# A change to a kernel

A Trainium2 kernel in raw Bass. Each change is traced through the code before it is run; then its result is given, and at the end why.

## The inputs

From the reference program:

~~~python
D_MODEL = 1024
BATCH = 1
SEQ = 128
DEPTH = 1
DEC_BATCH = 1
DEC_SEQ = 256
PAST_LEN = 128
GRID_W = 64
FOURIER_WIDTH = D_MODEL
N_FOURIER_GROUPS = 8
FOURIER_GROUP_DIM = FOURIER_WIDTH // N_FOURIER_GROUPS
N_RET_HEADS = D_MODEL // 256
RET_HEAD_DIM = 128
RET_WIDTH = N_RET_HEADS * RET_HEAD_DIM
CHUNK = 128
IN_WIDTH = FOURIER_WIDTH + 4 * RET_WIDTH + 2 * D_MODEL
N_EXPERTS = 64
N_EXPERT_GROUPS = 8
TOPK_GROUPS = 4
TOP_K = 8
EXPERT_DIM = 256
SHARED_DIM = 256
ROUTED_SCALE = 2.5
ROPE_BASE = 10000.0
EPS = 1e-6
kernel_name = 'hybrid_fnet_retention_moe_diffusion_step'
_drawn_inputs = setup_inputs
def setup_inputs(seed: int = 0) -> dict:
    key = jax.random.key(seed)
    ks = jax.random.split(key, 32)
    f32 = jnp.float32
    n = lambda i, shape, s: jax.random.normal(ks[i], shape, f32) * s
    gam = 1.0 - 2.0 ** (-5.0 - jnp.arange(N_RET_HEADS, dtype=f32))
    decay0 = jnp.log(gam) - jnp.log1p(-gam)
    st_shape = (DEC_BATCH, DEPTH, N_RET_HEADS, RET_HEAD_DIM, RET_HEAD_DIM)
    return {
        'x_prompt': n(0, (BATCH, SEQ, D_MODEL), 1.0),
        'x_sample': n(1, (DEC_BATCH, DEC_SEQ, D_MODEL), 1.0),
        'state_ret_fwd': n(2, st_shape, 0.5),
        'state_ret_bwd': n(3, st_shape, 0.5),
        'c': n(4, (DEC_BATCH, D_MODEL), 1.0),
        'c_ctx': n(5, (D_MODEL,), 1.0),
        'w_ada': n(6, (DEPTH, D_MODEL, 6 * D_MODEL), 0.5 * D_MODEL ** -0.5),
        'b_ada': n(7, (DEPTH, 6 * D_MODEL), 0.02),
        'norm1_g': 1.0 + n(8, (DEPTH, D_MODEL), 0.01),
        'norm2_g': 1.0 + n(9, (DEPTH, D_MODEL), 0.01),
        'w_in': n(10, (DEPTH, D_MODEL, IN_WIDTH), D_MODEL ** -0.5),
        'ret_decay_fwd': decay0[None] + n(11, (DEPTH, N_RET_HEADS), 0.01),
        'ret_decay_bwd': decay0[None] + n(12, (DEPTH, N_RET_HEADS), 0.01),
        'ret_gn_g': 1.0 + n(13, (DEPTH, RET_WIDTH), 0.01),
        'w_four_out': n(14, (DEPTH, FOURIER_WIDTH, D_MODEL), FOURIER_WIDTH ** -0.5),
        'w_ret_out': n(15, (DEPTH, RET_WIDTH, D_MODEL), RET_WIDTH ** -0.5),
        'w_out': n(16, (DEPTH, D_MODEL, D_MODEL), D_MODEL ** -0.5),
        'w_router': n(17, (DEPTH, D_MODEL, N_EXPERTS), D_MODEL ** -0.5),
        'router_bias': n(18, (DEPTH, N_EXPERTS), 0.01),
        'w_exp_gate': n(19, (DEPTH, N_EXPERTS, D_MODEL, EXPERT_DIM), D_MODEL ** -0.5),
        'w_exp_up': n(20, (DEPTH, N_EXPERTS, D_MODEL, EXPERT_DIM), D_MODEL ** -0.5),
        'w_exp_down': n(21, (DEPTH, N_EXPERTS, EXPERT_DIM, D_MODEL), EXPERT_DIM ** -0.5),
        'w_shared_gate': n(22, (DEPTH, D_MODEL, SHARED_DIM), D_MODEL ** -0.5),
        'w_shared_up': n(23, (DEPTH, D_MODEL, SHARED_DIM), D_MODEL ** -0.5),
        'w_shared_down': n(24, (DEPTH, SHARED_DIM, D_MODEL), SHARED_DIM ** -0.5),
        'final_norm_g': 1.0 + n(25, (D_MODEL,), 0.01),
    }
def setup_inputs(seed=0):
    import zlib
    import numpy as np
    out = dict(_drawn_inputs(seed))
    spreads = {}
    factors = {'state_ret_fwd': 5.785,
     'state_ret_bwd': 4.86,
     'norm1_g': 5.297,
     'norm2_g': 3.075,
     'ret_gn_g': 6.639,
     'final_norm_g': 5.604}
    for name, (base, spread) in spreads.items():
        noise = np.random.default_rng([zlib.crc32(name.encode()), seed]).standard_normal(out[name].shape)
        drawn = base * np.exp(spread * noise) if base else spread * noise
        out[name] = __import__('jax').numpy.asarray(drawn.astype(out[name].dtype))
    for name, factor in factors.items():
        out[name] = (out[name] * factor).astype(out[name].dtype)
    return out
~~~

## The kernel

This version passes the check below. Parts that the changes do not touch are left out, as marked.

~~~python
import numpy as np
import concourse.bass as bass
from concourse import mybir
from concourse.alu_op_type import AluOpType as ALU
from contextlib import ExitStack
F32 = mybir.dt.float32
BF16 = mybir.dt.bfloat16
I32 = mybir.dt.int32
ACT = mybir.ActivationFunctionType
AX = mybir.AxisListType
P = 128
D = 1024
KC = D // P
CTX, LAT = 128, 256
T = CTX + LAT
TT = T // P
H = 4
RW = H * P
G = 8
# ... lines 20 to 39 left out
NOVER = (T - SLOTS) // FSLOTS
KEEP = 4
ROW = D + E
BANKS = 8
def constants():
    a = np.arange
    parts = {}
    parts["ident"] = np.eye(P)
# ... lines 48 to 50 left out
    n = (CTX * P) ** -0.5
# ... lines 52 to 68 left out
    parts["token"] = np.tile(a(T)[None] - T, (P, 1))
# ... lines 70 to 72 left out
    cols = [p + 1, p + 1 + P, LAT - p, LAT - P - p, CTX - 1 - p, p,
            p % SLOTS + 1, p % FSLOTS + 1, p, p % 32 == 0, p % 32 == 1, 0 * p + 1,
            *[np.where(p // FSLOTS % 2 == h, p % FSLOTS + 1, 1e6) for h in range(2)]]
    parts["cols"] = np.stack([np.asarray(c, float) for c in cols], 1)
    at, out, n = {}, [], 0
    for k in ["ident", "cols"] + [k for k in parts if k not in ("ident", "cols")]:
# ... lines 79 to 81 left out
        out.append(v.astype(np.float32))
    return np.concatenate(out, 1), at
def distances():
    delta = np.arange(3 * P)[None] - P - np.arange(P)[:, None]
    return np.concatenate([np.maximum(delta, 0), np.maximum(-delta, 0)], 1).astype(np.float32)
# ... lines 87 to 103 stand in the diff
        if g > 0:
            out.append((f"pos{g - 1}", "A"))
    for n, eng, sums in (("q", "V", "g1"), ("k", "V", "sc2"), ("v", "A", "sh2"), ("sw", "A", None)):
        out.extend((f"{n}{t}", eng) for t in range(TT))
        if sums:
            out.extend((f"{sums}{j}", "V") for j in range(2))
    for t in range(TT):
        out.extend([(f"qT{t}", "A"), (f"kT{t}", "V")])
    out.extend([("state0", "A"), ("state1", "A"), ("sc_ctx", "V")])
    out.extend((f"sc_lat{h}", "V") for h in range(H))
    out.append(("o0", "V"))
    for t in (1, 2):
        out.extend([(f"o{t}", "V"), (f"cross_f{t}", "V"), (f"cross_b{t}", "V")])
    for m in range(KC):
        out.extend([(f"gf{m}", "A"), (f"fo{m}", "V")])
        if m % 4 == 3:
            out.append((f"g2{m // 4}", "V"))
    out.extend((f"retT{t}", "V") for t in range(TT))
    for m in range(KC):
        out.extend([(f"gr{m}", "A"), (f"ro{m}", "V")])
    def turned(t):
        return [(f"h2T{t}0", "A"), (f"h2T{t}1", "V")]
    def back(t):
        return [(f"back{t}0", "A"), (f"back{t}1", "V")]
    out.extend((f"mix{t}{n}", "V") for t in range(2) for n in range(2))
    out.extend(turned(0) + [("mix20", "V")] + turned(1) + back(0) + [("logitsT0", "A"), ("mix21", "V")])
    out.extend(back(1) + [("logitsT1", "A"), ("logits0", "A"), ("logits1", "A")] + turned(2))
    out.extend([("sgu0", "S"), ("logitsT2", "A"), ("sgu1", "S"), ("logits2", "A")] + back(2) + [("sgu2", "S")])
    out.extend([("rank", "V"), ("count", "V"), ("shT0", "A"), ("rankT", "A"), ("shT1", "A"), ("slots0", "V"), ("slots1", "V"),
                ("start", "V"), ("shT2", "A"), ("sd00", "V"), ("sd01", "V"), ("items", "V"), ("shift", "V"), ("sd10", "V"),
                ("rank_f", "V"), ("expert_f", "V"), ("sd11", "V"), ("tokens0a", "A"), ("tokens0b", "A"), ("sd20", "V"), ("sd21", "V")])
    return out
TILES = psum_tiles()
TILE_AT = {name: n for n, (name, _) in enumerate(TILES)}
TURN = {}
for _n, (_name, _eng) in enumerate(TILES):
# ... lines 140 to 146 stand in the diff
    y_prompt, y_sample, new_f, new_b = outs
    ctx = ExitStack()
    with ctx:
        def sb(name, shape, dt=F32):
            return ctx.enter_context(nc.sbuf_tensor(name, shape, dt))
        ring = sb("ring", [P, NSLOT * EXPERT])
        C = sb("consts_sb", [P, NCONST])
        x = sb("x", [P, TT, D])
        hT = sb("hT", [P, KC, T])
        U = sb("U", [P, 3072])
        Fm = sb("Fm", [P, 3072])
        VG = sb("VG", [P, 3072])
        QK = sb("QK", [P, 3072])
# ... lines 160 to 162 left out
        AB = sb("AB", [P, 2, 768])
        work = sb("work", [P, 1024])
        small = sb("small", [P, 320])
# ... lines 166 to 175 left out
        ps = [ctx.enter_context(nc.psum_tensor(f"bank{i}", [P, 512], F32)) for i in range(BANKS)]
        mod_rows = nc.dram_tensor("mod_rows", [4, 2, D], F32, kind="Internal").ap()
        h2_rows = nc.dram_tensor("h2_rows", [T, ROW], F32, kind="Internal").ap()
        sems = {}
        def sem(name):
            if name not in sems:
                sems[name] = ctx.enter_context(nc.semaphore(name))
            return sems[name]
        def const(name, rows=P):
            a, b = CONST_AT[name]
            return C[0:rows, a:b]
        ident = const("ident")
        cols = const("cols")
        uT = U[:, :].rearrange("p (g t) -> p g t", g=G)
        q_nat = U[:, 0:1536].rearrange("p (t n) -> p t n", t=TT)
        k_nat = U[:, 1536:3072].rearrange("p (t n) -> p t n", t=TT)
        sc_sb = U[:, 0:2560].rearrange("p (h n) -> p h n", h=5)
        mergedT = uT
        fmixT = Fm[:, :].rearrange("p (g t) -> p g t", g=G)
        v_nat = VG[:, 0:1536].rearrange("p (t n) -> p t n", t=TT)
        g_nat = VG[:, 1536:3072].rearrange("p (t n) -> p t n", t=TT)
        qT = QK[:, 0:1536].rearrange("p (h t) -> p h t", h=H)
        kT = QK[:, 1536:3072].rearrange("p (h t) -> p h t", h=H)
        retT = qT
        kw = AB[:, :, 0:512]
        lg = small[:, 0:8]
        pw = small[:, 8:32].rearrange("p (c h) -> p c h", c=6)
        ssq = small[:, 32:35]
        rstd = small[:, 35:38]
        dec = small[:, 40:48]
        gn_col = small[:, 48:52]
        s8 = small[:, 56:136].rearrange("p (n c) -> p n c", c=8)
        hst = small[:, 136:184].rearrange("p (n c) -> p n c", c=4)
        AB1 = AB[:, :, :].rearrange("p a b -> p (a b)")
        scale_col = small[:, 184:200].rearrange("p (k c) -> p k c", c=2)
        shift_col = small[:, 200:216].rearrange("p (k c) -> p k c", c=2)
# ... lines 212 to 218 stand in the diff
        scale_in2 = small[:, 280:288]
        shift_in2 = small[:, 288:296]
        diag_2 = work[:, 512:512 + T].rearrange("p (t q) -> p t q", t=TT)
        def rows_of(buf, at):
            return buf[:, at:at + 2048].rearrange("p (c n) -> p c n", c=2)
        DTf = DT[:, :, :].rearrange("p h n -> p (h n)")
        S0f = S0[:, :, :, :].rearrange("p a h e -> p (a h e)")
        wr = DTf[:, 1024:1536].rearrange("p (k e) -> p k e", k=KC)
        dist = MB[:, 0:768]
# ... lines 228 to 234 stand in the diff
            "sc2": (8, AB1[0:2, 0:1024], None),
            "sh2": (6, work[0:2, 0:1024], None),
            "g2": (10, AB1[0:2, 0:1024], QK[0:2, 2048:3072]),
        }
        MOD_AT = {"g1": 0, "sc2": 1, "sh2": 2, "g2": 3}
        g1_rows = rows_of(VG, 0)
        g2_rows = rows_of(U, 0)
        HN = [VG[:, 0:1024], VG[:, 1024:2048], VG[:, 2048:3072]]
        sg_w = Fm[:, 0:2048].rearrange("p (k f) -> p k f", k=KC)
        su_w = QK[:, 1024:3072].rearrange("p (k f) -> p k f", k=KC)
        sd_w = [Fm[:, 2048:3072], QK[:, 0:1024]]
        hTf = hT[:, :, :].rearrange("p k t -> p (k t)")
        y_sum = hTf.rearrange("p (t n d) -> p t n d", t=TT, n=2)
        xg = [VG[:, 1920:1920 + ROW], QK[:, 0:ROW]]
        xT = QK[:, 2048:3072].rearrange("p (k s) -> p k s", k=KC)
# ... lines 250 to 252 left out
        picked = VG[:, 768:768 + T]
        slotT = VG[:, 1152:1152 + KEEP * T // 2].bitcast(BF16).rearrange("p (n t) -> p n t", n=KEEP)
        slotT_next = U[:, 2624:2624 + T].bitcast(BF16).rearrange("p (h t) -> p h t", h=2)
        slotT_half = MB[:, 0:2 * T].bitcast(BF16).rearrange("p (n t) -> p n t", n=DUOS + 1)
        expert_of = S0f[:, E:E * (DUOS + 1)].rearrange("p (n e) -> p n e", n=DUOS)
        expert_next = VG[:, 1920 + ROW:1920 + ROW + E]
        y_hi = Fm[:, 0:512].bitcast(BF16)
        y_mid = Fm[:, 512:1024].bitcast(BF16)
        y_lo = Fm[:, 1024:1536].bitcast(BF16)
        y_rest = Fm[:, 1536:2560]
        s_silu = AB1[:, 0:256]
        s_hid = [AB1[:, 256:512], AB1[:, 512:768], AB1[:, 768:1024]]
        fin_g = AB1[:, 0:1024]
# ... lines 266 to 270 left out
        rankT = U[0:E, 2048:2048 + T]
        rankT_bf = U[0:E, 2048 + T:2048 + T + T // 2].bitcast(BF16)
        rank_f = MB[:, 768:768 + T // 2].bitcast(BF16)
        expert_f = S0f[:, 0:E]
        logitsT = AB1[:, 1024:1024 + T]
        sel_bf = sb("sel_bf", [P, TT, E], BF16)
        bias_row = sb("bias_row", [P, E])
        rg = work[:, :]
# ... lines 279 to 281 left out
        over = rg[0:E, 264:264 + NOVER]
        since, mine, rounds, ahead = [rg[0:E, 280 + n * P:280 + (n + 1) * P] for n in range(4)]
        round_at = rg[0:1, 800:800 + FURTHER]
        tab = DTf[0:1, TT * E:TT * E + 2 * P + 1].bitcast(I32)
# ... lines 286 to 292 stand in the diff
        w_sg = A["w_shared_gate"].rearrange("o (p k) n -> (o p) k n", p=P)
        w_su = A["w_shared_up"].rearrange("o (p k) n -> (o p) k n", p=P)
        w_sd = A["w_shared_down"].rearrange("o (p k) n -> (o p) k n", p=P)
        w_eg = A["w_exp_gate"].rearrange("o e (p k) f -> (o e p) (k f)", p=P)
        w_eu = A["w_exp_up"].rearrange("o e (p k) f -> (o e p) (k f)", p=P)
        w_ed = A["w_exp_down"].rearrange("o e (p j) d -> (o e p) (j d)", p=P)
        b_ada = A["b_ada"]
        def piece(name):
            s = PIECE_AT[name] % NPIECE_SLOTS
            return ring[:, s * PIECE:(s + 1) * PIECE]
        def piece_landed(eng, name):
            n = PIECE_AT[name]
            eng.wait_ge(sem(f"piece_slot{n % NPIECE_SLOTS}"), LANDED[name])
        LANDED, at = {}, [0] * NPIECE_SLOTS
        for n, name in enumerate(PIECES):
# ... lines 308 to 313 left out
        def emptied(eng, name):
            eng.wait_ge(sem(f"emptied_{TILES[TILE_AT[name]][1]}"), TURN[name])
        def computed(eng, name):
            eng.wait_ge(sem("tile_done"), TILE_AT[name] + 1)
        for name in ("tile_done", "emptied_A", "emptied_V", "emptied_S", "emptied_M", "emptied_N"):
# ... lines 319 to 339 left out
        def pieces_done(sp, lo, hi):
            last = len(PIECES)
            slots = range(lo // PIECE, (hi - 1) // PIECE + 1)
            computed(sp, LAST_READ[PIECES[max(n for n in range(last) if n % NPIECE_SLOTS in slots)]])
        @block.sync
        def _(sp):
# ... lines 346 to 349 left out
            sp.dma_start(C[:, 0:NFIRST], consts[:, 0:NFIRST]).then_inc(sem("ident_in"), 16)
            for n, name in enumerate(PIECES):
                if name == "win1":
                    sp.dma_start(C[:, NFIRST:NCONST], consts[:, NFIRST:NCONST]).then_inc(sem("consts_in"), 16)
                dst = piece(name).rearrange("p (k n) -> p k n", k=KC)
                if n >= NPIECE_SLOTS:
                    computed(sp, LAST_READ[PIECES[n - NPIECE_SLOTS]])
# ... lines 357 to 360 left out
                elif name.startswith("win"):
                    i = int(name[3:])
                    sp.dma_start(dst, w_in[:, :, i * 512:(i + 1) * 512]).then_inc(landed, 16)
# ... lines 364 to 369 left out
                else:
                    sp.dma_start(piece(name).rearrange("p (k n) -> p k n", k=H), w_ret).then_inc(landed, 16)
            computed(sp, "fo7")
# ... lines 373 to 383 left out
            computed(sp, "ro7")
# ... lines 385 to 428 left out
        def gather(pool, n, k, landed):
            stand_alone(pool, "pool_passed")
            pool.indirect_dma_start(xg[n], None, h2_rows, bass.IndirectOffsetOnAxis(idx[:, k:k + 1], 0),
                                    bounds_check=T - 1, oob_is_err=False).then_inc(sem(landed), 16)
# ... lines 433 to 441 stand in the diff
            computed(pool, "sh11")
            pool.dma_start(dist, dists).then_inc(sem("dist_in"), 16)
            pool.dma_start(dec[:, 0:4], A["ret_decay_fwd"][0:1, :].broadcast_to([P, H])).then_inc(sem("decay_in"), 16)
            pool.dma_start(dec[:, 4:8], A["ret_decay_bwd"][0:1, :].broadcast_to([P, H])).then_inc(sem("decay_in"), 16)
            pool.dma_start(S0[:, 0, :, :], A["state_ret_fwd"][0, 0].rearrange("h d e -> d h e")).then_inc(sem("state_in"), 16)
            pool.dma_start(S0[:, 1, :, :], A["state_ret_bwd"][0, 0].rearrange("h d e -> d h e")).then_inc(sem("state_in"), 16)
            pool.dma_start(gn_col, A["ret_gn_g"].rearrange("o (h p) -> (o p) h", p=P), allow_slow_non_contiguous=True).then_inc(sem("gn_in"), 16)
            pool.dma_start(bias_row[:, :], A["router_bias"][0:1, :].broadcast_to([P, E])).then_inc(sem("router_in"), 16)
            def bias_row_of(name, i):
                pool.dma_start(SECTION[name][2], b_ada[0:1, i * D:(i + 1) * D].broadcast_to([2, D])).then_inc(sem(f"{name}_bias_in"), 16)
# ... lines 452 to 457 left out
            def load_rows(name, out):
                pool.wait_ge(sem(f"{name}_stored"), 16)
                src = mod_rows[MOD_AT[name], :, :].rearrange("c n -> (c n)").rearrange("(o n) -> o n", o=1).broadcast_to([P, 2 * D])
# ... lines 461 to 467 left out
            emptied(pool, "state1")
            pool.dma_start(new_f[0, 0].rearrange("h d e -> d h e"), state_sb[:, 0, :, :]).then_inc(sem("states_written"), 16)
            pool.dma_start(new_b[0, 0].rearrange("h d e -> d h e"), state_sb[:, 1, :, :]).then_inc(sem("states_written"), 16)
            computed(pool, "sc_lat3")
            bias_row_of("g2", 5)
            emptied(pool, "sc_lat3")
# ... lines 474 to 476 left out
            computed(pool, "retT2")
            load_rows("g1", g1_rows)
            computed(pool, "mix21")
            load_rows("g2", g2_rows)
            for t in range(TT):
                emptied(pool, f"back{t}0")
                emptied(pool, f"back{t}1")
                pool.dma_start(h2_rows[t * P:(t + 1) * P, 0:D], HN[t]).then_inc(sem("h2_written"), 16)
            pool.wait_ge(sem("w_ready"), 2)
            pool.dma_start(h2_rows[:, D:ROW].rearrange("(t p) e -> p t e", p=P), r_w).then_inc(sem("w_written"), 16)
            pool.wait_ge(sem("h2_written"), 16 * TT)
            pool.wait_ge(sem("w_written"), 16)
            for p in range(2):
                pool.wait_ge(sem("slots_ready"), p + 1)
                if p == 1:
                    computed(pool, "sd21")
                gather(pool, p, p, f"gathered{p}")
            computed(pool, "shT2")
            pool.dma_start(fin_g, A["final_norm_g"].rearrange("(o n) -> o n", o=1).broadcast_to([P, D])).then_inc(sem("fin_in"), 16)
            for p in range(2, LAST + 1):
                pool.wait_ge(sem("slots_ready"), p + 1)
                if p == 2:
                    computed(pool, "tokens0b")
# ... lines 500 to 508 left out
        def _(pe):
            mm = nc.tensor.matmul
            turn = [0]
            def bank(name):
                n = TILE_AT[name]
                assert n == turn[0], (name, TILES[turn[0]])
                turn[0] += 1
                if n >= BANKS:
                    before, eng = TILES[n - BANKS]
                    pe.wait_ge(sem(f"emptied_{eng}"), TURN[before])
                return ps[n % BANKS]
            def done(ins):
                ins.then_inc(sem("tile_done"), 1)
            def row_sums(name, i, parts=(0, 1)):
                for j in parts:
                    w = piece(f"ada{i + j}").rearrange("p (k n) -> p k n", k=KC)
                    o = bank(f"{name}{j}")
                    piece_landed(pe, f"ada{i + j}")
                    for k in range(KC):
# ... lines 528 to 571 stand in the diff
                            ins = mm(o[:, n * 256:(n + 1) * 256], uT[:, g, t * P:(t + 1) * P], const("dft_chan"), start=True, stop=True)
                        done(ins)
                if g > 0:
                    gg = g - 1
                    emptied(pe, f"chan{gg}b")
                    a = AB[:, gg % 2, :].rearrange("p (t n) -> p t n", t=TT)
                    o = bank(f"pos{gg}")
                    cctx = const("dft_ctx")
                    clat = const("dft_lat")
                    for s in range(2):
                        mm(o[:, 0:CTX], a[:, 0, s * P:(s + 1) * P], cctx[:, s * P:(s + 1) * P], start=(s == 0), stop=(s == 1))
                    for n in range(4):
                        tc, s = n // 2, n % 2
                        ins = mm(o[:, CTX:T], a[:, 1 + tc, s * P:(s + 1) * P], clat[:, n * LAT:(n + 1) * LAT], start=(n == 0), stop=(n == 3))
                    done(ins)
            for i, (name, sums) in enumerate((("q", "g1"), ("k", "sc2"), ("v", "sh2"), ("sw", None))):
                w = piece(f"win{2 + i}").rearrange("p (k n) -> p k n", k=KC)
                piece_landed(pe, f"win{2 + i}")
                for t in range(TT):
                    o = bank(f"{name}{t}")
                    for k in range(KC):
                        ins = mm(o[:, :], hT[:, k, t * P:(t + 1) * P], w[:, k, :], start=(k == 0), stop=(k == KC - 1))
                    done(ins)
                if sums:
                    row_sums(sums, SECTION[sums][0])
            for t in range(TT):
                for name, nat in (("q", q_nat), ("k", k_nat)):
                    if t:
                        pe.wait_ge(sem(f"{name}_rotated"), t)
                    else:
                        emptied(pe, f"{name}0")
                    o = bank(f"{name}T{t}")
                    for h in range(H):
                        ins = nc.tensor.transpose(o[:, h * P:(h + 1) * P], nat[:, t, h * P:(h + 1) * P], ident)
                    done(ins)
            emptied(pe, "v2")
            for d in range(2):
                pe.wait_ge(sem("kw_ready"), d + 1)
                o = bank(f"state{d}")
                for h in range(H):
                    ins = mm(o[:, h * P:(h + 1) * P], kw[:, d, h * P:(h + 1) * P], v_nat[:, 0, h * P:(h + 1) * P], start=True, stop=True)
                done(ins)
            emptied(pe, "qT2")
            emptied(pe, "kT2")
            o = bank("sc_ctx")
            for h in range(H):
                ins = mm(o[:, h * P:(h + 1) * P], kT[:, h, 0:P], qT[:, h, 0:P], start=True, stop=True)
            done(ins)
            for h in range(H):
                o = bank(f"sc_lat{h}")
                for j in range(2):
                    ins = mm(o[:, j * LAT:(j + 1) * LAT], kT[:, h, (1 + j) * P:(2 + j) * P], qT[:, h, CTX:T], start=True, stop=True)
                done(ins)
            emptied(pe, "sc_ctx")
            o = bank("o0")
            for h in range(H):
                ins = mm(o[:, h * P:(h + 1) * P], sc_sb[:, 4, h * P:(h + 1) * P], v_nat[:, 0, h * P:(h + 1) * P], start=True, stop=True)
            done(ins)
            pe.wait_ge(sem("state_in"), 32)
            for t in (1, 2):
                o = bank(f"o{t}")
                for h in range(H):
                    emptied(pe, f"sc_lat{h}")
                    for j in range(2):
                        ins = mm(o[:, h * P:(h + 1) * P], sc_sb[:, h, j * LAT + (t - 1) * P:j * LAT + t * P],
                                 v_nat[:, 1 + j, h * P:(h + 1) * P], start=(j == 0), stop=(j == 1))
                done(ins)
                for d, name in ((0, "cross_f"), (1, "cross_b")):
                    o = bank(f"{name}{t}")
                    for h in range(H):
                        ins = mm(o[:, h * P:(h + 1) * P], qT[:, h, t * P:(t + 1) * P], S0[:, d, h, :], start=True, stop=True)
                    done(ins)
            emptied(pe, "pos7")
            for m in range(KC):
                i = m // 4
                if m % 4 == 0:
                    piece_landed(pe, f"win{6 + i}")
                    piece_landed(pe, f"four{i}")
# ... lines 650 to 860 left out
            def slots_of_duo(p):
# ... lines 862 to 868 left out
                spread_rows(ps[7], ident, 2 * j, 2, expert_f).then_inc(sem("slots_done"), 1)
# ... lines 870 to 959 left out
        def _(act):
            chain = [0]
            turns = [0]
            def link(ins):
                chain[0] += 1
                ins.then_inc(sem("act_chain"), 1)
                act.wait_ge(sem("act_chain"), chain[0])
            def tile(name):
                act.wait_ge(sem("tile_done"), TILE_AT[name] + 1)
                return ps[TILE_AT[name] % BANKS]
            def emptied_by(ins, name):
                assert TURN[name] == turns[0] + 1, name
                turns[0] += 1
                ins.then_inc(sem("emptied_A"), 1)
            act.wait_ge(sem("cond_in"), 32)
            for c in range(2):
                nc.scalar.activation(condr[:, :, c::2], cond[:, c, :].unsqueeze(2).broadcast_to([P, KC, 16]), ACT.Silu).then_inc(sem("cond_ready"), 1)
            act.wait_ge(sem("x_in"), 32)
            for t in range(TT):
                if t:
                    act.wait_ge(sem("ssq1"), t)
# ... lines 981 to 995 stand in the diff
                emptied_by(nc.scalar.copy(fmixT[:, g, :], o[:, 0:T]), name)
            act.wait_ge(sem("dec_abs"), 1)
            nc.scalar.activation(s8[:, 1, :], s8[:, 0, :], ACT.Exp, scale=-1.0).then_inc(sem("dec_exp"), 1)
            act.wait_ge(sem("dec_u"), 1)
# ... lines 1000 to 1010 left out
            for t in range(TT):
                o = tile(f"qT{t}")
                emptied_by(nc.scalar.mul(qT[:, :, t * P:(t + 1) * P], o[:, :].rearrange("p (h t) -> p h t", h=H), float(P) ** -0.5), f"qT{t}")
# ... lines 1014 to 1019 left out
            for kind in ("gf", "gr"):
                for m in range(KC):
                    n = m + (KC if kind == "gr" else 0)
                    if n >= 2:
                        emptied(act, f"{'fo' if n - 2 < KC else 'ro'}{(n - 2) % KC}")
                    o = tile(f"{kind}{m}")
                    emptied_by(nc.scalar.activation(tmpg[:, m % 2, :], o[:, 0:T], ACT.Sigmoid), f"{kind}{m}")
            def squares(t):
# ... lines 1028 to 1030 left out
                nc.scalar.activation(rstd[:, t:t + 1], rstd[:, t:t + 1], ACT.Sqrt).then_inc(sem("std2"), 1)
            def turned_2(t):
                o = tile(f"h2T{t}0")
                c = 0 if t == 0 else 1
                for k in range(4):
                    ins = nc.scalar.activation(hT[:, k, t * P:(t + 1) * P], o[:, k * P:(k + 1) * P], ACT.Identity,
                                               bias=shift_2[:, c, k:k + 1], scale=scale_2[:, c, k:k + 1])
# ... lines 1038 to 1047 left out
            def shared_silu(t):
                o = tile(f"sgu{t}")
                if t:
                    emptied(act, f"sgu{t - 1}")
# ... lines 1052 to 1077 left out
            nc.scalar.copy(rankT_bf, o[0:E, 0:T]).then_inc(sem("rankT_ready"), 1)
# ... lines 1079 to 1129 left out
            for t in range(TT):
# ... lines 1131 to 1133 left out
                nc.scalar.activation(rstd[:, t:t + 1], rstd[:, t:t + 1], ACT.Sqrt).then_inc(sem("std3"), 1)
        @block.vector
        def _(dve):
            v = nc.vector
            chain = [0]
            turns = [0]
            def link(ins):
                chain[0] += 1
                ins.then_inc(sem("vec_chain"), 1)
                dve.wait_ge(sem("vec_chain"), chain[0])
            def tile(name):
                dve.wait_ge(sem("tile_done"), TILE_AT[name] + 1)
                return ps[TILE_AT[name] % BANKS]
            def emptied_by(ins, name):
                assert TURN[name] == turns[0] + 1, name
                turns[0] += 1
                ins.then_inc(sem("emptied_V"), 1)
            def row_sum(name, parts=(0, 1)):
                _, row, bias = SECTION[name]
                if bias is not None:
                    dve.wait_ge(sem(f"{name}_bias_in"), 16)
                for j in parts:
                    cut = slice(j * 512, (j + 1) * 512)
                    o = tile(f"{name}{j}")
                    if bias is None:
                        link(v.tensor_copy(row[:, cut], o[0:2, :]))
                    else:
                        link(v.tensor_tensor(row[:, cut], o[0:2, :], bias[:, cut], ALU.add))
                    for q in (32, 64):
                        link(v.tensor_tensor(row[:, cut], o[q:q + 2, :], row[:, cut], ALU.add))
                    emptied_by(v.tensor_tensor(row[:, cut], o[96:98, :], row[:, cut], ALU.add), f"{name}{j}")
                    dve.wait_ge(sem("emptied_V"), turns[0])
                    stand_alone(dve, f"{name}_row")
# ... lines 1167 to 1197 stand in the diff
                    dve.wait_ge(sem("tile_done"), TILE_AT[f"pos{g - 2}"] + 1)
                o = tile(f"chan{g}a")
                emptied_by(v.tensor_copy(a[:, 0:512], o[:, :]), f"chan{g}a")
                o = tile(f"chan{g}b")
# ... lines 1202 to 1211 left out
            link(v.reciprocal(s8[:, 6, :], s8[:, 4, :]))
# ... lines 1213 to 1224 left out
            for c in range(6):
                d = 0 if c in (0, 1, 4) else H
                ins = v.tensor_scalar(pw[:, c, :], lg[:, d:d + H], cols[:, c:c + 1], None, ALU.mult)
# ... lines 1228 to 1230 left out
            v.tensor_copy(cbf[:, 0, :], const("before")).then_inc(sem("cbf_ready"), 1)
            v.memset(cbf[:, 1, :], 1.0).then_inc(sem("cbf_ready"), 1)
            v.tensor_copy(ident_bf[:, :], ident[0:E, 0:E]).then_inc(sem("cbf_ready"), 1)
            for name, nat in (("q", q_nat), ("k", k_nat)):
                for t in range(TT):
# ... lines 1236 to 1241 left out
                    cosb = cos.unsqueeze(1).broadcast_to([P, H, P])
                    sin4 = sin.rearrange("p (a b f) -> p a b f", a=2, b=2)
                    src = o[:, :].rearrange("p (h a b f) -> p h a b f", h=H, a=2, b=2)
                    dst = work[:, 0:512].rearrange("p (h a b f) -> p h a b f", h=H, a=2, b=2)
                    for s in range(2):
                        link(v.tensor_tensor(dst[:, :, :, s, :], src[:, :, :, 1 - s, :],
                                             sin4[:, :, s, :].unsqueeze(1).broadcast_to([P, H, 2, 32]), ALU.mult))
                    ins = v.tensor_tensor(work[:, 512:1024].rearrange("p (h n) -> p h n", h=H), o[:, :].rearrange("p (h n) -> p h n", h=H), cosb, ALU.mult)
                    emptied_by(ins, f"{name}{t}")
                    dve.wait_ge(sem("emptied_V"), turns[0])
                    v.tensor_tensor(nat[:, t, :], work[:, 0:512], work[:, 512:1024], ALU.add).then_inc(sem(f"{name}_rotated"), 1)
# ... lines 1253 to 1256 left out
            by_k = lambda a: a.unsqueeze(1).broadcast_to([P, 2, KC])
# ... lines 1258 to 1266 left out
            for d in range(2):
                v.tensor_tensor(kw[:, d, :].rearrange("p (h n) -> p h n", h=H), k_nat[:, 0, :].rearrange("p (h n) -> p h n", h=H),
                                pw[:, 4 + d, :].unsqueeze(2).broadcast_to([P, H, P]), ALU.mult).then_inc(sem("kw_ready"), 1)
# ... lines 1270 to 1279 left out
            for t in range(TT):
# ... lines 1281 to 1286 left out
                dve.wait_ge(sem("emptied_V"), turns[0])
                if t:
                    for d, name in ((0, "cross_f"), (1, "cross_b")):
# ... lines 1290 to 1292 left out
                        dve.wait_ge(sem("emptied_V"), turns[0])
# ... lines 1294 to 1319 left out
            for m in range(KC):
# ... lines 1321 to 1324 left out
                dve.wait_ge(sem("emptied_V"), turns[0])
                v.tensor_tensor(mergedT[:, m, :], mergedT[:, m, :], work[:, 0:T], ALU.add).then_inc(sem("merged"), 1)
                dve.wait_ge(sem("merged"), m + 1)
            def mixed(t, n):
# ... lines 1329 to 1332 left out
                dve.wait_ge(sem("emptied_V"), turns[0])
# ... lines 1334 to 1339 left out
            def norm_2(t):
                dve.wait_ge(sem("ssq2"), t + 1)
                r = rstd[:, t:t + 1]
                v.tensor_scalar(r, ssq[:, t:t + 1], 1.0 / D, EPS, ALU.mult, ALU.add).then_inc(sem("var2"), 1)
                dve.wait_ge(sem("std2"), t + 1)
                link(v.reciprocal(r, r))
                v.tensor_scalar(diag_2[:, t, :], ident, r, None, ALU.mult).then_inc(sem("diag2_ready"), 1)
# ... lines 1347 to 1433 left out
            def picks(p, k, slotT_k, o_rank, slot_col):
                v.tensor_scalar(slotT_k, o_rank, cols[:, slot_col:slot_col + 1], None, ALU.is_equal).then_inc(sem("slot_found"), 1)
# ... lines 1436 to 1438 left out
                v.tensor_scalar(idx[:, k:k + 1], idx_f[:, k:k + 1], float(T), None, ALU.add).then_inc(sem("slots_ready"), 1)
# ... lines 1440 to 1442 left out
            dve.wait_ge(sem("emptied_V"), turns[0])
# ... lines 1444 to 1447 left out
            dve.wait_ge(sem("emptied_V"), turns[0])
# ... lines 1449 to 1459 left out
            dve.wait_ge(sem("emptied_V"), turns[0])
# ... lines 1461 to 1476 left out
            dve.wait_ge(sem("emptied_V"), turns[0])
# ... lines 1478 to 1484 left out
            dve.wait_ge(sem("emptied_V"), turns[0])
# ... lines 1486 to 1493 left out
            dve.wait_ge(sem("emptied_V"), turns[0])
# ... lines 1495 to 1523 left out
            def pair_weights(p):
                dve.wait_ge(sem(f"gathered{p % 2}"), 16 * (p // 2 + 1))
                for n in range(2):
                    half = slice(n * SLOTS, (n + 1) * SLOTS)
                    v.tensor_copy(cw[half, 0:1], xg[p % 2][half, D + 2 * p + n:D + 2 * p + n + 1]).then_inc(sem("weights_ready"), 1)
                dve.wait_ge(sem("weights_ready"), 2 * (p + 1))
            def picks_of_duo(p, k, halves, onehot):
# ... lines 1531 to 1533 left out
                for h in range(2):
                    v.tensor_scalar(halves[h], ps[6][:, 0:T], cols[:, 12 + h:13 + h], None, ALU.is_equal).then_inc(sem("half_found"), 1)
# ... lines 1536 to 1538 left out
            def weights_of_duo(p, b, onehot):
                v.scalar_tensor_tensor(picked[:, 0:E], xg[b][:, D:ROW], 1.0, onehot, ALU.mult, ALU.mult, accum_out=cw[:, 0:1]).then_inc(sem("weights_ready"), 2)
# ... lines 1541 to 1597 left out
            def residual(t):
                cut = slice(t * D, (t + 1) * D)
                link(v.tensor_tensor(work[:, :], hTf[:, cut], gate[t], ALU.mult))
                v.tensor_tensor(x[:, t, :], x[:, t, :], work[:, :], ALU.add).then_inc(sem("x2_ready"), 1)
                dve.wait_ge(sem("x2_ready"), t + 1)
            def final_norm(t):
                dve.wait_ge(sem("ssq3"), t + 1)
                v.tensor_scalar(rstd[:, t:t + 1], ssq[:, t:t + 1], 1.0 / D, EPS, ALU.mult, ALU.add).then_inc(sem("var3"), 1)
                dve.wait_ge(sem("std3"), t + 1)
                link(v.reciprocal(rstd[:, t:t + 1], rstd[:, t:t + 1]))
                v.scalar_tensor_tensor(x[:, t, :], x[:, t, :], rstd[:, t:t + 1], fin_g, ALU.mult, ALU.mult).then_inc(sem("out_ready"), 1)
# ... lines 1609 to 1637 left out
~~~

## The check

Each version is built for the chip and then run in the instruction-level simulator with its race detector on. The run must end, and the outputs must be finite and agree with the reference within bounds. A version can fail by a data race, a semaphore race, a deadlock, NaN or inf, wrong values, a read of memory that it has not written, or a refusal by the build. The simulator fills memory that was never written with NaN and refuses most reads of bytes that still belong to an earlier tile.

## Change 1, to the kernel above

~~~diff
--- before.py
+++ after.py
@@ -87,17 +87,15 @@
 CONST_AT = constants()[1]
 NCONST = max(b for _, b in CONST_AT.values())
 NFIRST = CONST_AT["cols"][1]
-PIECES = ["ada2", "ada3", "ada0", "ada1", "win0", "win1", "win2", "ada4", "ada5", "win3", "ada8", "ada9", "win4", "ada6", "ada7",
+PIECES = ["ada2", "ada3", "win0", "ada0", "ada1", "win1", "win2", "ada4", "ada5", "win3", "ada8", "ada9", "win4", "ada6", "ada7",
           "win5", "win6", "four0", "ada10", "win7", "four1", "ada11", "win8", "win9", "ret", "out0", "out1"]
 PIECE_AT = {name: n for n, name in enumerate(PIECES)}
 def psum_tiles():
     out = []
     h1 = [(f"h1T{k}", "M" if k % 2 else "N") for k in range(KC)]
-    out.extend([("sc10", "V"), ("sc11", "V"), ("sc1_col", "V")])
-    out.extend(h1[0:4])
-    out.extend([("sh10", "V"), ("sh11", "V"), ("sh1_col", "V")])
-    out.extend(h1[4:8])
-    out.extend((f"uf{g}", "A") for g in range(G))
+    out.extend([("cols1", "V"), ("sc10", "V")] + h1 + [("sc1t0", "V"), ("sc11", "V"), ("sc1t1", "V")])
+    out.extend([("uf0", "A"), ("uf1", "A"), ("sh10", "V"), ("sh11", "V"), ("uf2", "A"), ("sh1t0", "V"), ("sh1t1", "V"), ("uf3", "A"),
+                ("ush", "V"), ("uf4", "A"), ("ushT", "V"), ("uf5", "A"), ("uf6", "A"), ("uf7", "A")])
     for g in range(G + 1):
         if g < G:
             out.extend([(f"chan{g}a", "V"), (f"chan{g}b", "V")])
@@ -140,7 +138,7 @@
     TURN[_name] = sum(e == _eng for _, e in TILES[:_n + 1])
 LAST_READ = {f"ada{i}": f"{name}{i % 2}" for name, i0 in (("sh1", 0), ("sc1", 2), ("g1", 4), ("sh2", 6), ("sc2", 8), ("g2", 10))
              for i in (i0, i0 + 1)}
-LAST_READ |= {"win0": "uf3", "win1": "uf7", "win2": "q2", "win3": "k2", "win4": "v2", "win5": "sw2", "win6": "gf3",
+LAST_READ |= {"win0": "ush", "win1": "uf7", "win2": "q2", "win3": "k2", "win4": "v2", "win5": "sw2", "win6": "gf3",
               "four0": "fo3", "win7": "gf7", "four1": "fo7", "win8": "gr3", "win9": "gr7", "ret": "ro7",
               "out0": "mix20", "out1": "mix21"}
 def trunk_kernel(nc, A, outs, consts, dists):
@@ -212,7 +210,12 @@
         gain_in = small[:, 216:224]
         scale_in = small[:, 224:232]
         shift_in = small[:, 232:240]
-        diag = work[:, 0:T].rearrange("p (t q) -> p t q", t=TT)
+        vectors = AB1[0:3 * KC, 0:P]
+        x_hat = U[:, :].rearrange("p (t d) -> p t d", t=TT)
+        hT_scaled = Fm[:, :].rearrange("p (k t) -> p k t", k=KC)
+        shift_rep = AB1[:, 512:768].rearrange("p (k m) -> p k m", k=KC)
+        uf_shift = small[:, 296:304].rearrange("p (g c) -> p g c", c=2)
+        shift_row = QK[:, 2048:2560]
         scale_2 = small[:, 240:256].rearrange("p (c k) -> p c k", c=2)
         shift_2 = small[:, 256:272].rearrange("p (c k) -> p c k", c=2)
         gain_in2 = small[:, 272:280]
@@ -228,7 +231,7 @@
         tmpg = S0f[:, 0:2 * T].rearrange("p (b t) -> p b t", b=2)
         state_sb = MB[:, :].rearrange("p (d h e) -> p d h e", d=2, h=H)
         shT_sb = MB[:, 0:768].rearrange("p (t j q) -> p t j q", t=TT, j=2)
-        row_1 = {"sc1": QK[:, 0:1024], "sh1": U[:, 0:1024]}
+        row_1 = {"sc1": QK[:, 0:1024], "sh1": QK[:, 1024:2048]}
         junk = {1: VG[:, 2048:3072], 2: VG[:, 2048:3072], 3: QK[:, 0:1024]}
         SECTION = {
             "g1": (4, QK[0:2, 0:1024], QK[0:2, 1024:2048]),
@@ -286,7 +289,7 @@
         tab_expert, tab_valid = tab[0:1, 0:P], tab[0:1, P:2 * P]
         tab_rounds = tab[0:1, 2 * P:2 * P + 1]
         w_ada = A["w_ada"].rearrange("o (p k) n -> (o p) k n", p=P)
-        w_in = A["w_in"].rearrange("o (p k) n -> (o p) k n", p=P)
+        w_in = A["w_in"].rearrange("o (k p) n -> (o p) k n", p=P)
         w_four = A["w_four_out"].rearrange("o (k p) n -> (o p) k n", p=P)
         w_out = A["w_out"].rearrange("o (k p) n -> (o p) k n", p=P)
         w_ret = A["w_ret_out"].rearrange("o (k p) n -> (o p) k n", p=P)
@@ -433,9 +436,10 @@
         @block.gpsimd
         def _(pool):
             columns = lambda a: a.rearrange("o (p k) -> (o p) k", p=P)
-            pool.dma_start(gain_in, columns(A["norm1_g"])).then_inc(sem("columns_in"), 16)
-            pool.dma_start(scale_in, columns(b_ada[0:1, D:2 * D])).then_inc(sem("columns_in"), 16)
-            pool.dma_start(shift_in, columns(b_ada[0:1, 0:D])).then_inc(sem("columns_in"), 16)
+            rows = lambda a: a.rearrange("o (k p) -> (o k) p", p=P)
+            pool.dma_start(vectors[0:KC, :], rows(A["norm1_g"])).then_inc(sem("vectors_in"), 16)
+            pool.dma_start(vectors[KC:2 * KC, :], rows(b_ada[0:1, D:2 * D])).then_inc(sem("vectors_in"), 16)
+            pool.dma_start(vectors[2 * KC:3 * KC, :], rows(b_ada[0:1, 0:D])).then_inc(sem("vectors_in"), 16)
             pool.dma_start(gain_in2, columns(A["norm2_g"])).then_inc(sem("columns2_in"), 16)
             pool.dma_start(scale_in2, columns(b_ada[0:1, 4 * D:5 * D])).then_inc(sem("columns2_in"), 16)
             pool.dma_start(shift_in2, columns(b_ada[0:1, 3 * D:4 * D])).then_inc(sem("columns2_in"), 16)
@@ -528,44 +532,69 @@
                         q = k % 4 * 32
                         ins = mm(o[q:q + 32, :], condr[:, k, :], w[:, k, :], start=(k < 4), stop=(k >= KC - 4))
                     done(ins)
-            def column_sums(name):
-                emptied(pe, f"{name}1")
-                o = bank(f"{name}_col")
-                for k in range(KC):
-                    ins = mm(o[:, 2 * k:2 * k + 2], row_1[name][:, k::KC], cols[:, 9:11], start=True, stop=True)
+            def row_turned(name, j):
+                emptied(pe, f"{name}{j}")
+                o = bank(f"{name}t{j}")
+                for k in range(4):
+                    ins = nc.tensor.transpose(o[:, k * P:(k + 1) * P], row_1[name][:, (4 * j + k) * P:(4 * j + k + 1) * P], ident)
                 done(ins)
             def turned_1(k):
                 o = bank(f"h1T{k}")
                 for t in range(TT):
-                    pe.wait_ge(sem("diag_ready"), t + 1)
-                    ins = mm(o[:, t * P:(t + 1) * P], x[:, t, k::KC], diag[:, t, :], start=True, stop=True)
+                    ins = nc.tensor.transpose(o[:, t * P:(t + 1) * P], x_hat[:, t, k * P:(k + 1) * P], ident)
                 done(ins)
+            pe.wait_ge(sem("ident_in"), 16)
+            pe.wait_ge(sem("vectors_in"), 48)
+            done(nc.tensor.transpose(bank("cols1")[:, 0:3 * KC], vectors, ident[0:3 * KC, 0:3 * KC]))
             pe.wait_ge(sem("cond_ready"), 2)
-            row_sums("sc1", 2)
-            pe.wait_ge(sem("ident_in"), 16)
-            column_sums("sc1")
-            for k in range(4):
+            row_sums("sc1", 2, (0,))
+            pe.wait_ge(sem("x_normed_V"), 2)
+            pe.wait_ge(sem("x_normed_A"), 1)
+            for k in range(KC):
                 turned_1(k)
-            row_sums("sh1", 0)
-            column_sums("sh1")
-            for k in range(4, KC):
-                turned_1(k)
-            emptied(pe, "h1T6")
-            emptied(pe, "h1T7")
+            row_turned("sc1", 0)
+            row_sums("sc1", 2, (1,))
+            row_turned("sc1", 1)
             def features(tile, w, m, rhs, kc):
                 o = bank(tile)
                 for k in range(kc):
                     ins = mm(o[:, 0:T], w[:, k, m * P:(m + 1) * P], rhs[:, k, :], start=(k == 0), stop=(k == kc - 1))
                 done(ins)
-            for g in range(G):
-                if g % 4 == 0:
-                    piece_landed(pe, f"win{g // 4}")
-                features(f"uf{g}", piece(f"win{g // 4}").rearrange("p (k n) -> p k n", k=KC), g % 4, hT, KC)
+            win0, win1 = [piece(f"win{i}").rearrange("p (k n) -> p k n", k=KC) for i in range(2)]
+            piece_landed(pe, "win0")
+            pe.wait_ge(sem("scaled_V"), 4)
+            pe.wait_ge(sem("scaled_A"), 4)
+            features("uf0", win0, 0, hT_scaled, KC)
+            features("uf1", win0, 1, hT_scaled, KC)
+            row_sums("sh1", 0)
+            features("uf2", win0, 2, hT_scaled, KC)
+            row_turned("sh1", 0)
+            row_turned("sh1", 1)
+            features("uf3", win0, 3, hT_scaled, KC)
+            pe.wait_ge(sem("shift_ready"), 1)
+            o = bank("ush")
+            for k in range(KC):
+                q = k % 4 * 32
+                ins = mm(o[q:q + 32, :], shift_rep[:, k, :], win0[:, k, :], start=(k < 4), stop=(k >= KC - 4))
+            done(ins)
+            piece_landed(pe, "win1")
+            pe.wait_ge(sem("shifted_V"), 4)
+            pe.wait_ge(sem("shifted_A"), 4)
+            features("uf4", win1, 0, hT, KC)
+            emptied(pe, "ush")
+            o = bank("ushT")
+            for g in range(4):
+                ins = nc.tensor.transpose(o[:, g * P:(g + 1) * P], shift_row[:, g * P:(g + 1) * P], ident)
+            done(ins)
+            for g in range(5, G):
+                features(f"uf{g}", win1, g % 4, hT, KC)
             for g in range(G + 1):
                 if g == 0:
                     pe.wait_ge(sem("consts_in"), 16)
                 if g < G:
                     emptied(pe, f"uf{g}")
+                    if g < 4:
+                        pe.wait_ge(sem("uf_shifted"), g + 1)
                     for tiles, part in (((0, 1), "a"), ((2,), "b")):
                         o = bank(f"chan{g}{part}")
                         for n, t in enumerate(tiles):
@@ -981,15 +1010,29 @@
                 nc.scalar.activation(junk[1], x[:, t, :], ACT.Square, accum_out=ssq[:, t:t + 1]).then_inc(sem("ssq1"), 1)
             act.wait_ge(sem("var1"), 1)
             nc.scalar.activation(rstd, rstd, ACT.Sqrt).then_inc(sem("std1"), 1)
-            emptied(act, "sh1_col")
+            act.wait_ge(sem("rstd1"), 1)
+            nc.scalar.mul(x_hat[:, 2, :], x[:, 2, :], rstd[:, 2:3]).then_inc(sem("x_normed_A"), 1)
+            act.wait_ge(sem("vectors_ready"), 1)
             for k in range(1, KC, 2):
                 o = tile(f"h1T{k}")
-                nc.scalar.activation(hT[:, k, 0:CTX], o[:, 0:CTX], ACT.Identity, bias=shift_col[:, k, 0:1], scale=scale_col[:, k, 0:1])
-                nc.scalar.activation(hT[:, k, CTX:T], o[:, CTX:T], ACT.Identity, bias=shift_col[:, k, 1:2], scale=scale_col[:, k, 1:2]).then_inc(sem("emptied_M"), 1)
-            for g in range(G):
+                nc.scalar.mul(hT_scaled[:, k, :], o[:, 0:T], gain_in[:, k:k + 1]).then_inc(sem("emptied_M"), 1)
+            for k in range(1, KC, 2):
+                act.wait_ge(sem("scale_ready"), k // 4 + 1)
+                act.wait_ge(sem("emptied_M"), k // 2 + 1)
+                nc.scalar.mul(hT_scaled[:, k, 0:CTX], hT_scaled[:, k, 0:CTX], scale_col[:, k, 0:1])
+                nc.scalar.mul(hT_scaled[:, k, CTX:T], hT_scaled[:, k, CTX:T], scale_col[:, k, 1:2]).then_inc(sem("scaled_A"), 1)
+            def features(g):
                 name = f"uf{g}"
                 o = tile(name)
                 emptied_by(nc.scalar.copy(uT[:, g, :], o[:, 0:T]), name)
+            for g in range(3):
+                features(g)
+            act.wait_ge(sem("shift_ready"), 1)
+            for k in range(1, KC, 2):
+                nc.scalar.activation(hT[:, k, 0:CTX], hT_scaled[:, k, 0:CTX], ACT.Identity, bias=shift_col[:, k, 0:1])
+                nc.scalar.activation(hT[:, k, CTX:T], hT_scaled[:, k, CTX:T], ACT.Identity, bias=shift_col[:, k, 1:2]).then_inc(sem("shifted_A"), 1)
+            for g in range(3, G):
+                features(g)
             for g in range(G):
                 name = f"pos{g}"
                 o = tile(name)
@@ -1167,31 +1210,57 @@
             dve.wait_ge(sem("ssq1"), TT)
             v.tensor_scalar(rstd, ssq, 1.0 / D, EPS, ALU.mult, ALU.add).then_inc(sem("var1"), 1)
             dve.wait_ge(sem("std1"), 1)
-            link(v.reciprocal(rstd, rstd))
-            dve.wait_ge(sem("ident_in"), 16)
-            for t in range(TT):
-                v.tensor_scalar(diag[:, t, :], ident, rstd[:, t:t + 1], None, ALU.mult).then_inc(sem("diag_ready"), 1)
-            def row_1_copies(name):
-                for j in range(2):
-                    o = tile(f"{name}{j}")
-                    emptied_by(v.tensor_copy(row_1[name][:, j * 512:(j + 1) * 512], o[:, :]), f"{name}{j}")
-            by_cond = lambda a: a.unsqueeze(2).broadcast_to([P, KC, 2])
-            pair_cols = lambda o: o[:, 0:2 * KC].rearrange("p (k c) -> p k c", c=2)
-            dve.wait_ge(sem("columns_in"), 48)
-            link(v.scalar_tensor_tensor(scale_in, scale_in, 1.0, gain_in, ALU.add, ALU.mult))
-            row_1_copies("sc1")
-            o = tile("sc1_col")
-            emptied_by(v.tensor_tensor(scale_col, pair_cols(o), by_cond(gain_in), ALU.mult), "sc1_col")
+            v.reciprocal(rstd, rstd).then_inc(sem("rstd1"), 1)
+            dve.wait_ge(sem("rstd1"), 1)
+            for t in range(2):
+                v.tensor_scalar(x_hat[:, t, :], x[:, t, :], rstd[:, t:t + 1], None, ALU.mult).then_inc(sem("x_normed_V"), 1)
+            def row_1_copy(name, j):
+                o = tile(f"{name}{j}")
+                emptied_by(v.tensor_copy(row_1[name][:, j * 512:(j + 1) * 512], o[:, :]), f"{name}{j}")
+            def quarters(o, n):
+                return o[:, 0:n * P].rearrange("p (k q r) -> p k r q", k=n, q=4)[:, :, 0:2, :]
+            def columns_of(name, j, out, base):
+                o = tile(f"{name}t{j}")
+                some = slice(4 * j, 4 * j + 4)
+                emptied_by(v.tensor_reduce(out[:, some, :], quarters(o, 4), AX.X, ALU.add), f"{name}t{j}")
+                dve.wait_ge(sem("emptied_V"), turns[0])
+                return v.tensor_tensor(out[:, some, :], out[:, some, :], base[:, some].unsqueeze(2).broadcast_to([P, 4, 2]), ALU.add)
+            o = tile("cols1")
+            emptied_by(v.tensor_copy(small[:, 216:240], o[:, 0:3 * KC]), "cols1")
             dve.wait_ge(sem("emptied_V"), turns[0])
-            link(v.tensor_tensor(scale_col, scale_col, by_cond(scale_in), ALU.add))
-            row_1_copies("sh1")
-            o = tile("sh1_col")
-            emptied_by(v.tensor_tensor(shift_col, pair_cols(o), by_cond(shift_in), ALU.add), "sh1_col")
-            dve.wait_ge(sem("emptied_V"), turns[0])
+            v.tensor_scalar(scale_in, scale_in, 1.0, None, ALU.add).then_inc(sem("vectors_ready"), 1)
+            dve.wait_ge(sem("vectors_ready"), 1)
+            row_1_copy("sc1", 0)
             for k in range(0, KC, 2):
                 o = tile(f"h1T{k}")
-                v.tensor_scalar(hT[:, k, 0:CTX], o[:, 0:CTX], scale_col[:, k, 0:1], shift_col[:, k, 0:1], ALU.mult, ALU.add)
-                v.tensor_scalar(hT[:, k, CTX:T], o[:, CTX:T], scale_col[:, k, 1:2], shift_col[:, k, 1:2], ALU.mult, ALU.add).then_inc(sem("emptied_N"), 1)
+                v.tensor_scalar(hT_scaled[:, k, :], o[:, 0:T], gain_in[:, k:k + 1], None, ALU.mult).then_inc(sem("emptied_N"), 1)
+            def scaled(j):
+                columns_of("sc1", j, scale_col, scale_in).then_inc(sem("scale_ready"), 1)
+                dve.wait_ge(sem("scale_ready"), j + 1)
+                for k in range(4 * j, 4 * j + 4, 2):
+                    dve.wait_ge(sem("emptied_N"), k // 2 + 1)
+                    v.tensor_scalar(hT_scaled[:, k, 0:CTX], hT_scaled[:, k, 0:CTX], scale_col[:, k, 0:1], None, ALU.mult)
+                    v.tensor_scalar(hT_scaled[:, k, CTX:T], hT_scaled[:, k, CTX:T], scale_col[:, k, 1:2], None, ALU.mult).then_inc(sem("scaled_V"), 1)
+            scaled(0)
+            row_1_copy("sc1", 1)
+            scaled(1)
+            row_1_copy("sh1", 0)
+            row_1_copy("sh1", 1)
+            link(columns_of("sh1", 0, shift_col, shift_in))
+            link(columns_of("sh1", 1, shift_col, shift_in))
+            v.tensor_copy(shift_rep.rearrange("p k (r c) -> p k r c", c=2), shift_col.unsqueeze(2).broadcast_to([P, KC, 16, 2])).then_inc(sem("shift_ready"), 1)
+            for k in range(0, KC, 2):
+                v.tensor_scalar(hT[:, k, 0:CTX], hT_scaled[:, k, 0:CTX], shift_col[:, k, 0:1], None, ALU.add)
+                v.tensor_scalar(hT[:, k, CTX:T], hT_scaled[:, k, CTX:T], shift_col[:, k, 1:2], None, ALU.add).then_inc(sem("shifted_V"), 1)
+            o = tile("ush")
+            emptied_by(v.tensor_copy(shift_row, o[:, :]), "ush")
+            o = tile("ushT")
+            emptied_by(v.tensor_reduce(uf_shift, quarters(o, 4), AX.X, ALU.add), "ushT")
+            dve.wait_ge(sem("emptied_V"), turns[0])
+            for g in range(4):
+                emptied(dve, f"uf{g}")
+                v.tensor_scalar(uT[:, g, 0:CTX], uT[:, g, 0:CTX], uf_shift[:, g, 0:1], None, ALU.add)
+                v.tensor_scalar(uT[:, g, CTX:T], uT[:, g, CTX:T], uf_shift[:, g, 1:2], None, ALU.add).then_inc(sem("uf_shifted"), 1)
             for g in range(G):
                 a = AB[:, g % 2, :]
                 if g >= 2:
~~~

### Trace

1. The diff, hunk by hunk.
 - `PIECES` moves `win0` before `ada0`. `psum_tiles` opens with a new order: `cols1`, `sc1t*`, `sh1t*`, `ush`, `ushT`.
 - `LAST_READ["win0"]` becomes `"ush"`.
 - New views: `vectors` (AB1[0:24,0:128]), `x_hat` (U), `hT_scaled` (Fm), `shift_rep` (AB1[:,512:768]), `uf_shift` (small 296:304), `shift_row` (QK 2048:2560). `diag` goes.
 - `row_1["sh1"]` moves from U[:,0:1024] to QK[:,1024:2048].
 - `w_in` rows change from `(p k)` to `(k p)`.
 - Pool loads three row blocks with `vectors_in`; `columns_in` goes.
 - PE uses transposes, `ush` and `ushT`, and waits `x_normed_*`, `scaled_*`, `shifted_*`, `uf_shifted`.
 - ACT normalises x tile 2, handles odd k, and splits the `uf` evacuations.
 - DVE normalises tiles 0 and 1, handles even k, forms the columns, and corrects `uT` groups 0..3.

2. Tile order. The indices are cols1 0, sc10 1, h1T0..7 2..9, sc1t0 10, sc11 11, sc1t1 12, uf0 13, uf1 14, sh10 15, sh11 16, uf2 17, sh1t0 18, sh1t1 19, uf3 20, ush 21, uf4 22, ushT 23, uf5..7 24..26, chan0a 27. PE calls `bank` in exactly that order. DVE's V turns run cols1, sc10, sc1t0, sc11, sc1t1, sh10, sh11, sh1t0, sh1t1, ush, ushT, as the code evacuates them. ACT's A turns are uf0..7. The `TURN` asserts hold.

3. Does slot reuse stall for ever? sc1t0 needs h1T0 emptied, which DVE does after `vectors_ready` and sc10. uf0 needs h1T3 (ACT, no wait on scale). ush needs uf0, and ACT copies uf0..2 before it waits for `shift_ready`. `shift_ready` needs sh1t0 and sh1t1, both issued before ush. uf4 needs `shifted_A` 4, which does not depend on uf3's evacuation. chan0a waits for sh1t1. No cycle appears.

4. Pieces. `win0` is n=2, `ada0` 3, `ada1` 4, `win1` 5. With 3 slots, `win1` waits for ush, which needs only earlier pieces; with more slots it waits for earlier readers or for none. `win0`'s last reader is ush, after uf3.

5. Layout. `x_hat[:, t, k*P:(k+1)*P]` puts feature k*128+p on partition p, matching `w_in` `(k p)`. The vector rows are also `(k p)`, and `w_ada` contracts over cond, so it keeps its order. The cols1 transpose takes [24,128] with a 24×24 identity and gives [128,24], copied onto small 216:240: gain, scale, shift.

6. Column sums. sc10 holds four 32-row quarters; row 32q+m is condition m%2. After transposing, `quarters` takes r=0,1 and reduces over q, giving [P,4,2]. The four `start=True` matmuls go to four different quadrants, and the Trainium skill's PSUM page says groups in different quadrants of one bank are independent. Scale is x̂·gain·(1+b+sum), the old product. ush sums k and k+4 in each quarter, and `uf_shift` is added to groups 0..3 only, while groups 4..7 use shifted hT. The algebra holds.

7. Same-engine dependencies. In-place scaling on ACT waits for `emptied_M` 1,2,3,4 for k=1,3,5,7 and `scale_ready` 1,1,2,2. The later shift reads come after `tile("uf0")`, before which PE waited for `scaled_A` 4. DVE's shift comes after sh1t0, behind PE's wait for `scaled_V` 4. `rstd` is covered by `rstd1`; `uf_shift` by the `emptied_V` wait.

8. Overlays. uT overwrites x_hat only after uf0, when all h1T tiles are done. fmixT overwrites Fm after pos0, later than every `hT_scaled` read. chan0b overwrites `shift_rep` after ush. The removed DVE wait on `ident_in` is covered through cols1, because PE waits for it first.

9. QK[:,1024:2048]: who else writes it? `SECTION["g1"]` is `(4, QK[0:2, 0:1024], QK[0:2, 1024:2048])`, and `bias_row_of` DMAs into `SECTION[name][2]`. So the g1 bias lands on partitions 0 and 1 of the exact columns that now hold the sh1 rows. Before the change those rows were in U, and nothing else printed used this part of QK at that time.

10. When is that DMA ordered? Pool waits `computed(pool, "sh11")`, that is `tile_done` 17, then issues the loads ending in `bias_row`, then defines `bias_row_of`. The call for g1 is in the lines left out (452 to 457 or 461 to 467). Its neighbours on Pool are sh11 before it and `emptied(pool, "state1")` after it. It must precede g1's row sum, since DVE waits for `g1_bias_in` 16. With no later wait, the DMA may write QK[0:2,1024:2048] once sh11 is computed. At that same value DVE starts `row_1_copy("sh1", 1)` into QK[:,1536:2048], and PE then transposes these rows for sh1t0 and sh1t1. No printed wait puts the bias after sh1t1, and none puts it before `row_1_copy("sh1", 0)`.

11. Can an unseen wait close it? A wait for a later tile could stand in those lines. The old code gave no reason for one, since the destination was free; the g2 bias, whose destination was busy, has its printed `computed(pool, "sc_lat3")`. This stays open but leans towards a race. If the bias landed last, the shifts would be wrong too, and if first, the bias would be lost.

12. Other places. The tile count before chan0a grows from 22 to 27, so later tiles move five banks. The routed phase uses fixed `ps[6]` and `ps[7]`, and its entry waits are left out. tokens0a and tokens0b move to banks 2 and 3, sd20 and sd21 to 4 and 5. `nc.scalar.mul` gets a [P,1] operand; the ScalarE page allows a per-partition scale, though the helper's handling is not printed.

13. Weighing. Arithmetic, turns and new handshakes hold. The strongest fault is the unordered g1 bias DMA against the sh1 rows in QK[0:2,1024:2048], first met right after sh11. The moved banks come second. The forecast is a data race, with doubt because the call itself is unseen.

Verdict before the run: it fails with a data race (chance of passing: 36 in 100).

### Result

The version failed with a data race.

~~~text
RaceCondition: Single-core race (core 0)
WRITE(QK) without proper synchronization with prior op READ(QK) which is PE instruction #90, but this WRITE is only synchronized with PE instructions through #81. The current op is SDMA packets on SWDGE queue 0 (qPoolDynamic) engines 0,1 (#13 on engine 0).
Prior Instruction I-1487 :  PE Matmult wait:S[emptied_V]>=3 out=[dt.float32@bank2_set:[[512, 128], [1, 128]]] in=[dt.float32@consts_sb_set:[[2968, 128], [1, 128]], dt.float32@QK_set+1024:[[3072, 128], [1, 128]]] start_tensor_calc=True stop_tensor_calc=True is_transpose=True tile_size=(128, 128) tile_position=(0, 0) 
Current Instruction I-1081 :  PL DMACopy out=[dt.float32@QK_set+1024:[[3072, 2], [1, 1024]]] in=[dt.float32@in_b_ada_set+2048:[[0, 2], [1, 1024]]] queue=qPoolDynamic mode=Copy oob_is_err=True cce_op=AluOpType.bypass single_packet=False ant_dge_precooked=False  update:S[g1_bias_in]+=16
~~~

## Trying a fix

Steps 9 and 10 found it: DMACopy I-1081 writes the g1 bias into QK+1024 while transpose I-1487, PE instruction #90 (sh1t0), reads there; the write is ordered only through #81. Pool's wait must reach sh1t1, the last read of those rows.

~~~diff
--- before.py
+++ after.py
@@ -444,5 +444,5 @@
             pool.dma_start(scale_in2, columns(b_ada[0:1, 4 * D:5 * D])).then_inc(sem("columns2_in"), 16)
             pool.dma_start(shift_in2, columns(b_ada[0:1, 3 * D:4 * D])).then_inc(sem("columns2_in"), 16)
-            computed(pool, "sh11")
+            computed(pool, "sh1t1")
             pool.dma_start(dist, dists).then_inc(sem("dist_in"), 16)
             pool.dma_start(dec[:, 0:4], A["ret_decay_fwd"][0:1, :].broadcast_to([P, H])).then_inc(sem("decay_in"), 16)
~~~

Tile sh1t1 completes after every transpose of the sh1 rows, and those follow both DVE copies, so the bias write comes after all of them. No printed wait before sh1t1 needs a load behind the moved wait, so no cycle appears. The risk left is a second fault that the race hid: the five-tile bank shift in the routed phase, or an unseen user of small[:, 296:304]. A pass is more likely than not. Chance of passing: 77 in 100.

The patched version passed the check.

The pass confirms that the race was Pool's too early wait; a chip was not tried. The patch cures the fault, since the bias write now follows the last transpose of the sh1 rows. It gives up an overlap: `dist`, the decays, the states, `gn_col` and `bias_row` now wait for `sh1t1` too. A `computed(pool, "sh1t1")` just after `bias_row`'s load, before `bias_row_of` is defined, would hold back less (not run).

## Why change 1 failed

The deciding rule comes from the message and the code: a write must be ordered after the earlier reads of the same bytes. The Trainium skill's overview calls unsynced concurrent access to one memory a real hazard. Before the change the sh1 rows lay in `U[:, 0:1024]`, away from the bias, so the early wait did no harm. A chip could lose sh1 row or bias values in partitions 0 and 1 of those `QK` columns (not run). A lost sh1 row value makes a shift wrong.

The trace in hindsight. The forecast was right, by the true cause. Steps 9 and 10 decided it. Step 11 has one false phrase: "If the bias landed last, the shifts would be wrong too". A bias landing after the `sh1t1` transposes harms nothing; to spoil the shifts it must land between an sh1 copy and its transpose.

Steps 10 and 11 had to leave open whether the left-out lines hold a later wait; the message settles that none there covers these reads. Step 12 named the move of the later tiles by five banks as a second risk. The patched version keeps that tile order and passed, so the check finds no fault there.

To carry over. When a scratch row moves into another buffer, list every other write that overlaps the new columns, DMAs included, and also those reached through a table such as `SECTION`. Then check that each one is ordered either after the last read of the scratch row, not just after the matmul that produced it, or before the row is written, with its own data already used by then.
